# A change to a kernel

A Trainium2 kernel in raw Bass. Each change is traced through the code before it is run; then its result is given, and at the end why.

## The inputs

From the reference program:

~~~python
D_MODEL = 1024
BATCH = 1
SEQ = 256
DEPTH = 2
GRID_W = 64
CTX_LEN = 256
N_MIXERS = 2
N_HEADS = 16
HEAD_DIM = D_MODEL // N_HEADS
NA_KH = 8
NA_KW = 16
NA_QCB = NA_KW
NA_KCB = 2 * NA_KW
WA_KV_HEADS = 4
WA_GROUPS = N_HEADS // WA_KV_HEADS
WA_WINDOW = 128
WA_BLOCK = 128
D_FF = 2816
FFN_RES = 0.5
ROPE_BASE = 10000.0
N_MOD = 9
ALPHA = (2 * DEPTH) ** 0.25
BETA = (8 * DEPTH) ** -0.25
LN_EPS = 1e-5
NEG_INF = -1e30
N_NA_LAYERS = (DEPTH + 1) // 2
N_WA_LAYERS = DEPTH // 2
EPS = 1e-6
FFN_DIM = 1408
Q_BLOCK = 128
SB_HEADS = 4
SB_HEAD_DIM = 64
SB_WIDTH = SB_HEADS * SB_HEAD_DIM
ML_HEADS = 4
ML_HEAD_DIM = 128
ML_WIDTH = ML_HEADS * ML_HEAD_DIM
ML_CHUNK = 128
ML_CONV = 4
ML_FORGET_BIAS_LO = 3.0
ML_FORGET_BIAS_HI = 6.0
MLA_HEADS = 4
MLA_NOPE = 64
MLA_ROPE = 32
MLA_QK = MLA_NOPE + MLA_ROPE
MLA_V = 64
MLA_WIDTH = MLA_HEADS * MLA_V
MLA_Q_RANK = 256
MLA_KV_RANK = 128
ROPE_THETA = 10000.0
N_BRANCH = 3
N_IN = sum(w for _, w in SEGMENTS)
_drawn_inputs = setup_inputs
def setup_inputs(seed=0):
    out = dict(first_inputs(seed))
    for name, value in second_inputs(seed + 1).items():
        if name != "x":
            out[name + "_2"] = value
    return out
def setup_inputs(seed=0):
    import zlib
    import numpy as np
    out = dict(_drawn_inputs(seed))
    spreads = {}
    factors = {'b_mod': 4.81,
     'na_rpb': 8.0,
     'wa_sinks': 8.0,
     'ffn1_norm_2': 4.368,
     'mix_norm_2': 3.165,
     'ml_conv_b_2': 50.69,
     'ml_out_norm_2': 7.252,
     'mla_q_norm_2': 8.0,
     'mla_kv_norm_2': 8.0,
     'mla_q_gain_2': 8.0,
     'mla_k_gain_2': 8.0,
     'ffn2_norm_2': 5.486}
    for name, (base, spread) in spreads.items():
        noise = np.random.default_rng([zlib.crc32(name.encode()), seed]).standard_normal(out[name].shape)
        drawn = base * np.exp(spread * noise) if base else spread * noise
        out[name] = __import__('jax').numpy.asarray(drawn.astype(out[name].dtype))
    for name, factor in factors.items():
        out[name] = (out[name] * factor).astype(out[name].dtype)
    return out
~~~

## The kernel

This version passes the check below. Parts that the changes do not touch are left out, as marked.

~~~python
from contextlib import ExitStack
import numpy as np
import concourse.bass as bass
from concourse import mybir
P = 128
D = 1024
KC = D // P
S = 256
T2 = 2 * S
FF = 2816
HALF = FF // 2
FC = HALF // P
FF2 = 1408
NH = 16
HD = 64
# ... lines 16 to 26 left out
QK = 96
# ... lines 28 to 34 left out
AX = mybir.AxisListType
# ... lines 36 to 38 left out
    def up(self, label=None):
        self.n += 1
        if label is not None:
            self.book[(self.name, label)] = self.n
        return self.sem, 1
    def here(self):
        return self.sem, self.n
    def at(self, *label):
        label = label[0] if len(label) == 1 else label
        if (self.name, label) not in self.book:
            self.book.setdefault("missing", set()).add((self.name, label))
        return self.sem, self.book.get((self.name, label), 1)
def columns(*widths):
    at, out = 0, {}
# ... lines 53 to 73 left out
        at, n = cols[name]
# ... lines 75 to 130 left out
        for half in range(halves):
# ... lines 132 to 156 left out
def build(nc, A, book):
# ... lines 158 to 161 left out
    def sb(name, shape, dt=F32, scope=ctx, ahead=0):
        if ahead:
            scope.enter_context(nc.sbuf_tensor("ahead_of_" + name, [P, ahead // 4], F32))
        return scope.enter_context(nc.sbuf_tensor(name, shape, dt))
# ... lines 166 to 169 left out
    banks = ctx.enter_context(nc.psum_tensor("banks", [P, 8, 512], F32))
# ... lines 171 to 213 left out
    u2 = sb("u2", [P, KC, 2, S], F32R, scope=block2, ahead=384)
    u2hi, u2lo = u2[:, :, 0], u2[:, :, 1]
# ... lines 216 to 222 left out
    gate = sb("gate", [P, 6, S], scope=block2)
# ... lines 224 to 262 left out
        at, n = cols[name]
        return table[:, at:at + n]
    def vec2(l, name, k=0, n=1):
        at = VEC2[name][0] + k
# ... lines 267 to 271 left out
    product = sem("product_done")
    evicted = sem("product_evicted")
# ... lines 274 to 290 left out
    PE_, ACT_, DVE_, POOL_ = tally("pe_step"), tally("act_step"), tally("dve_step"), tally("pool_step")
# ... lines 292 to 302 left out
    after_norm = [ph for name, ph in phases.items() if name.endswith((".in0", ".q", ".z"))]
    split_early = {ph.u0 + 1 for ph in after_norm}
    def split_hi(act, u, it=None, early=False):
        if u >= n_units or (it is None and u in split_early and not early):
            return
        act.wait_ge(landed[u % 2], plus(16 * (u // 2 + 1), 16, it))
        if u >= 2:
            act.wait_ge(product, plus(2 * (u - 1), 4, it))
        act.copy(whi[u % 2][:, 0:unit_size[u]], raw[u % 2][:, 0:unit_size[u]]).then_inc(hi_done, 1)
    def split_lo(dve, u, it=None, early=False):
        if u >= n_units or (it is None and u in split_early and not early):
            return
        n = unit_size[u]
        dve.wait_ge(hi_done, plus(u + 1, 2, it))
        dve.tensor_tensor(wlo[u % 2][:, 0:n], raw[u % 2][:, 0:n], whi[u % 2][:, 0:n].bitcast(F32),
                          ALU.subtract).then_inc(lo_done, 1)
    def split_piece(u, piece):
        n = unit_size[u] // 2
        return slice(piece * n, (piece + 1) * n)
    def split_hi_piece(act, u, piece):
        a = split_piece(u, piece)
        if piece == 0:
            act.wait_ge(landed[u % 2], 16 * (u // 2 + 1))
            act.wait_ge(product, 2 * (u - 1))
        ins = act.copy(whi[u % 2][:, a], raw[u % 2][:, a])
        if piece:
            ins.then_inc(hi_done, 1)
        else:
            ins.then_inc(*ACT_.up(("first half hi", u)))
    def split_lo_piece(dve, u, piece):
        a = split_piece(u, piece)
        if piece:
            dve.wait_ge(hi_done, u + 1)
        else:
            dve.wait_ge(*ACT_.at("first half hi", u))
        ins = dve.tensor_tensor(wlo[u % 2][:, a], raw[u % 2][:, a], whi[u % 2][:, a].bitcast(F32), ALU.subtract)
        if piece:
            ins.then_inc(lo_done, 1)
        else:
            ins.then_inc(*DVE_.up(("first half lo", u)))
    def split_lo_half(dve, u, piece):
        a = split_piece(u, piece)
        dve.wait_ge(hi_done, u + 1)
        ins = dve.tensor_tensor(wlo[u % 2][:, a], raw[u % 2][:, a], whi[u % 2][:, a].bitcast(F32), ALU.subtract)
        if piece:
            ins.then_inc(lo_done, 1)
        else:
            ins.then_inc(*DVE_.up(("first half lo", u)))
    def sweep(e, ph, one, tail=0):
        first = min(2, ph.n)
        for i in range(first):
            one(ph.u0 + i, i, None)
        pairs = (ph.n - first - 1 - tail) // 2 if ph.n >= 8 else 0
        if pairs:
            with e.Fori(0, pairs) as it:
                for j in range(2):
                    one(ph.u0 + first + j, 2 * it + (first + j), it)
        for i in range(first + 2 * pairs, ph.n):
            one(ph.u0 + i, i, None)
    def start_unit(pe, u, it=None, per=2):
        pe.wait_ge(lo_done, plus(u + 1, per, it))
        if u >= 2:
            pe.wait_ge(evicted, plus(u - 1, per, it))
    def bank(u, half):
        return 2 * (u % 2) + half
    def cols(t, u, k, a, b):
        return t[u % 2][:, k * 256 + a:k * 256 + b]
    def in_blocks(ap):
        if ap.shape[-1] % 16:
            return ap
        return ap.rearrange("p (m l c) -> p l m c", l=4, c=4)
    def feature_major(pe, u, half, chunks, x_hi, x_lo, T, out=None, arrived=None):
        out = banks[:, bank(u, half), 0:T] if out is None else out
        out = in_blocks(out)
        for n, k in enumerate(chunks):
            if arrived is not None:
                pe.wait_ge(*arrived(k))
            w_hi, w_lo = cols(whi, u, k, half * P, half * P + P), cols(wlo, u, k, half * P, half * P + P)
            x, low = in_blocks(x_hi[:, k, 0:T]), in_blocks(x_lo[:, k, 0:T])
            pe.matmul(out, w_hi, x, start=(n == 0), stop=False)
# ... lines 383 to 388 stand in the diff
            if arrived is not None:
                pe.wait_ge(*arrived(k))
            w_hi, w_lo = cols(whi, u, k, half * P, half * P + P), cols(wlo, u, k, half * P, half * P + P)
            x = both(k)
            if n < len(chunks) - 1:
                pe.matmul(whole, w_hi, in_blocks(x), start=(n == 0), stop=False)
                pe.matmul(high, w_lo, in_blocks(x[:, 0:S]), start=False, stop=False)
            else:
                pe.matmul(high, w_lo, in_blocks(x[:, 0:S]), start=False, stop=False)
                mm = pe.matmul(whole, w_hi, in_blocks(x), start=False, stop=True)
        return mm
    def chunk_product(pe, u, half, k, x_hi, x_lo, T):
        out = in_blocks(banks[:, bank(u, half), 0:T])
        w_hi, w_lo = cols(whi, u, k, half * P, half * P + P), cols(wlo, u, k, half * P, half * P + P)
        x, low = in_blocks(x_hi[:, k, 0:T]), in_blocks(x_lo[:, k, 0:T])
        pe.matmul(out, w_hi, x, start=(k == 0), stop=False)
        pe.matmul(out, w_hi, low, start=False, stop=False)
        return pe.matmul(out, w_lo, x, start=False, stop=(k == KC - 1))
    PARTS = ((0, S), (S, T2))
    def part_product(pe, u, half, k, x_hi, x_lo, part, start, stop):
        a, b = PARTS[part]
        out = in_blocks(banks[:, bank(u, half), a:b])
        w_hi, w_lo = cols(whi, u, k, half * P, half * P + P), cols(wlo, u, k, half * P, half * P + P)
        x, low = in_blocks(x_hi[:, k, a:b]), in_blocks(x_lo[:, k, a:b])
        pe.matmul(out, w_hi, x, start=start, stop=False)
        pe.matmul(out, w_hi, low, start=False, stop=False)
        return pe.matmul(out, w_lo, x, start=False, stop=stop)
    def part_unit(pe, u, half, chunks, x_hi, x_lo, part):
        for k in range(chunks):
            mm = part_product(pe, u, half, k, x_hi, x_lo, part, k == 0, k == chunks - 1)
        return mm
    def out_in_parts_pe(pe, ph, chunks, x_hi, x_lo, s):
        u2, u3 = ph.u0 + 2, ph.u0 + 3
        for u in (u2, u3):
            start_unit(pe, u)
            for half in range(2):
                part_unit(pe, u, half, chunks, x_hi, x_lo, 0).then_inc(latent_product, 1)
        for cc in range(4, KC):
            pe.wait_ge(*DVE_.at("h part", s, cc, 0))
            part_unit(pe, u2 + (cc - 4) // 2, cc % 2, chunks, x_hi, x_lo, 1).then_inc(product, 1)
            if cc == 4:
                part_means_pe(pe, s, 0)
    def part_means_pe(pe, s, part):
        a, b = PARTS[part]
        for bank_, summed, last, ready, name in (
                (4 + 2 * part, sums[:, 0, a:b], h[:, KC - 1, a:b], h_ready(s, KC - 1, part), "mean"),
                (5 + 2 * part, sums[:, 1, a:b], squares[:, (KC - 1) % 2, a:b], ACT_.at("sq", s, KC - 1, part), "means")):
            pe.wait_ge(*POOL_.at("sum" if name == "mean" else "sq sum", s, KC - 2, part))
            pe.matmul(banks[:, bank_, a:b], c("mean1024"), summed, start=True, stop=False)
            pe.wait_ge(*ready)
            pe.matmul(banks[:, bank_, a:b], c("mean1024"), last, start=False, stop=True)\
                .then_inc(*PE_.up((name, s, part)))
    def first_latents_pe(pe, u, s):
        pe.wait_ge(*DVE_.at("first half lo", u))
        pe.wait_ge(evicted, u - 1)
        for k in range(KC):
            if k == KC // 2:
                pe.wait_ge(lo_done, u + 1)
            pe.wait_ge(*DVE_.at("u", s, k, 0))
            for half in range(2):
                mm = part_product(pe, u, half, k, uhi, ulo, 0, k == 0, k == KC - 1)
                if s == 4 and k == KC - 1:
                    mm.then_inc(product, 1)
            if k == (6 if s == 2 else 3):
                part_means_pe(pe, s, 1)
    def first_two_units_pe(pe, ph, s):
        u0, u1 = ph.u0, ph.u0 + 1
        first_latents_pe(pe, u0, s)
        start_unit(pe, u1)
        for half in range(2):
            part_unit(pe, u1, half, KC, uhi, ulo, 0)
        for k in range(KC):
            pe.wait_ge(*DVE_.at("u", s, k, 1))
            for half in range(2):
                mm = part_product(pe, u0, half, k, uhi, ulo, 1, k == 0, k == KC - 1)
                if k == KC - 1:
                    mm.then_inc(product, 1)
        for half in range(2):
            part_unit(pe, u1, half, KC, uhi, ulo, 1).then_inc(product, 1)
    UNREAD_PRODUCTS = 24
    WITH_SHIFT = S + 2
    def centred_first_unit(pe, ph, s):
# ... lines 471 to 476 left out
        for k in range(KC):
            pe.wait_ge(*DVE_.at("centred input", s, k))
            for half in range(2):
                mm = chunk_product(pe, u, half, k, uhi, ulo, WITH_SHIFT)
                if k == KC - 1:
                    mm.then_inc(product, 1)
            if k == 1:
                means_pe(pe, s, S)
    def first_unit(pe, ph, s, x_hi, x_lo, T):
        u = ph.u0
        start_unit(pe, u)
        for k in range(KC):
            pe.wait_ge(*DVE_.at("u", s, k))
            for half in range(2):
                mm = chunk_product(pe, u, half, k, x_hi, x_lo, T)
                if k == KC - 1:
                    mm.then_inc(product, 1)
# ... lines 494 to 514 left out
    def mod_load(pool, n, it=None):
# ... lines 516 to 528 left out
    def mod_products(dve, n, it=None, source=None, ready=None):
# ... lines 530 to 582 left out
    def start_units_pe(pe):
        def chunk(u, k):
            for half in range(2):
                mm = chunk_product(pe, u, half, k, uhi, ulo, T2)
                if k == KC - 1:
                    mm.then_inc(product, 1)
# ... lines 589 to 603 left out
        at = VEC1["b_mod"][0] + n
# ... lines 605 to 636 left out
    def vectors_dve(dve, chunks, *parts):
# ... lines 638 to 640 left out
        at = VEC1["b_mod"][0]
# ... lines 642 to 646 left out
        for what, s in zip(parts[0::2], parts[1::2]):
            l, j = s // 3, s % 3
            for v in range(2):
# ... lines 650 to 656 left out
                if what == "gate":
# ... lines 658 to 667 left out
    VECTORS_AFTER = {
        "L0.ffn0.in0": ((2, 3), ("gate", 0)), "L0.ffn0.in1": ((4, 5), ("in", 1, "gate", 1)),
        "L0.k": ((6, 7, 8), ("in", 2, "gate", 2)), "L0.ffn1.in0": ((9, 10), ("in", 3)),
        "L0.ffn1.in1": ((11, 12), ("gate", 3)), "L1.ffn0.in0": ((13, 14), ("in", 4, "gate", 4)),
        "L1.ffn0.in1": ((15, 16, 17), ("in", 5, "gate", 5, "in", 6))}
# ... lines 673 to 807 left out
    def layer_input_act(act, s, T, ready, scale, shift, x_hi, src=None):
        for cc in range(KC):
            if ready is not None:
                act.wait_ge(*ready(cc))
            x = h[:, cc] if src is None else src(cc)
# ... lines 813 to 866 left out
    def last_evicted(ph):
        return lambda cc: (DVE_.at("half of last unit", ph.u0) if cc == KC - 2 else (evicted, ph.u0 + cc // 2 + 1))
    def out_of(s):
        return phases[{1: "L0.ffn0.out1", 2: "L0.wo", 3: "L0.ffn1.out1", 4: "L1.ffn0.out1"}[s]]
    def h_ready(s, cc, part):
        u = out_of(s).u0 + cc // 2
        if cc < 4 or (part == 1 and cc % 2):
            return evicted, u + 1
        return DVE_.at("h part", s, cc, part)
    def add_part_dve(dve, s, cc, part, gated_by, ready):
        a, b = PARTS[part]
        u, half = out_of(s).u0 + cc // 2, cc % 2
        if part:
            dve.wait_ge(product, 2 * u + half + 1)
# ... lines 881 to 883 left out
        ins = dve.scalar_tensor_tensor(h[:, cc, a:b], banks[:, bank(u, half), a:b], gated_by(cc, part),
                                       h[:, cc, a:b], ALU.mult, ALU.add)
        if part and half:
            ins.then_inc(evicted, 1)
        else:
            ins.then_inc(*DVE_.up(("h part", s, cc, part)))
# ... lines 890 to 1024 left out
    def norm_in_parts_act(act, s):
        u0 = out_of(s).u0
        split_hi(act, u0 + 1)
        for i in range(2):
            split_hi(act, u0 + i + 2)
            for cc in (2 * i, 2 * i + 1):
                act.wait_ge(evicted, u0 + i + 1)
# ... lines 1032 to 1063 left out
        before = None if cc <= 4 else part
# ... lines 1065 to 1111 left out
    def folded_hi_act(act, s, cc):
        l, name = FOLDED[s]
        act.activation(u2hi[:, cc, 0:S], h[:, cc, 0:S], ACT.Identity, scale=vec2(l, name, cc))\
            .then_inc(*ACT_.up(("u hi", s, cc)))
    def folded_lo_dve(dve, s, cc):
        l, name = FOLDED[s]
        dve.wait_ge(*ACT_.at("u hi", s, cc))
        dve.scalar_tensor_tensor(u2lo[:, cc, 0:S], h[:, cc, 0:S], vec2(l, name, cc),
                                 u2hi[:, cc, 0:S].bitcast(F32), ALU.mult, ALU.subtract)\
# ... lines 1121 to 1130 left out
    def first_z_units_pe(pe, l, s):
        u0 = phases[f"M{l}.z"].u0
        for u in (u0, u0 + 1):
            start_unit(pe, u)
            for k in range(KC):
                pe.wait_ge(*DVE_.at("first", s, k))
                for half in range(2):
                    mm = chunk_product(pe, u, half, k, yhi, ylo, S)
                    if k == KC - 1:
                        mm.then_inc(product, 1)
# ... lines 1141 to 1144 left out
        for k in range(KC):
            pe.wait_ge(*DVE_.at("u", s, k))
            for tile in range(2):
                ts = slice(tile * P, tile * P + P)
                out = in_blocks(banks[:, bank(u, tile), 0:256])
                w, low = in_blocks(cols(whi, u, k, 0, 256)), in_blocks(cols(wlo, u, k, 0, 256))
                pe.matmul(out, u2hi[:, k, ts], w, start=(k == 0), stop=False)
                pe.matmul(out, u2hi[:, k, ts], low, start=False, stop=False)
                mm = pe.matmul(out, u2lo[:, k, ts], w, start=False, stop=(k == KC - 1))
                if k == KC - 1:
                    mm.then_inc(product, 1)
    def first_z_dve(dve, l, i):
        u, out, name = phases[f"M{l}.z"].u0 + i, (sbq, sbk)[i], ("sbq scaled", "sbk scaled")[i]
        for half in range(2):
            dve.wait_ge(product, 2 * u + half + 1)
            dve.tensor_tensor(out[:, half], banks[:, bank(u, half), 0:S], rstd[:, 0:S], ALU.mult)\
# ... lines 1161 to 1180 left out
    def last_norm1_act(act, s):
        rstd_act(act, s, S, True)
        act.wait_ge(*DVE_.at("vX", s))
        for cc in range(KC):
            act.wait_ge(*DVE_.at("n", s, cc))
            act.activation(u2hi[:, cc, 0:S], h[:, cc, 0:S], ACT.Identity, scale=vX1[:, cc:cc + 1],
# ... lines 1187 to 1207 left out
    def first_z_act(act, l):
        u = phases[f"M{l}.z"].u0
        act.wait_ge(*DVE_.at("sbq bias"))
        for half in range(2):
            act.wait_ge(*DVE_.at("sbq scaled", l, half))
            ins = act.activation(sbq[:, half], sbq[:, half], ACT.Identity, scale=HD ** -0.5, bias=vec2(l, "b_sbq", half))
        ins.then_inc(evicted, 1)
# ... lines 1215 to 1224 left out
    seen, at = {}, 0
# ... lines 1226 to 1234 left out
    folded_seen, at = {}, 0
# ... lines 1236 to 1254 left out
    def folded_in_dve(dve, name, s, buf):
        ph = phases[name]
        def one(u, i, it):
# ... lines 1258 to 1264 left out
            dve.wait_ge(product, plus(2 * u + 1, 4, it))
            if f >= 2:
                dve.wait_ge(f_split, plus(f - 1, 2, it))
            dve.tensor_tensor(buf["a"][:, u % 2, 0:S], banks[:, bank(u, 0), 0:S], rstd[:, 0:S], ALU.mult)                .then_inc(f_scaled, 1)
            dve.wait_ge(product, plus(2 * u + 2, 4, it))
            if name in SHIFTED:
                b = bank(u, 0)
                dve.tensor_copy(small[:, 2 * (u % 2):2 * (u % 2) + 2], banks[:, b:b + 2, S]).then_inc(f_shift, 1)
            dve.tensor_tensor(buf["full"][:, u % 2, 0:S], banks[:, bank(u, 1), 0:S], rstd[:, 0:S], ALU.mult)                .then_inc(evicted, 1)
            if u == ph.u0 and s != 7 and name != "L1.ffn1.in1":
                split_lo(dve, u + 2)
            dve.wait_ge(evicted, plus(u + 1, 2, it))
# ... lines 1277 to 1291 left out
    def ffn_in_pe(pe, name, s, T, x_hi, x_lo):
        ph = phases[name]
        centred = CENTRED_IN.get(name)
        def one(u, i, it):
# ... lines 1296 to 1308 left out
            for half in range(2):
                if name.startswith("L1.ffn1"):
                    feature_major(pe, u, half, range(KC), uhi, ulo, WITH_SHIFT).then_inc(product, 1)
                else:
                    feature_major(pe, u, half, range(KC), x_hi, x_lo, T).then_inc(product, 1)
        sweep(pe, ph, one)
    def ffn_in_act(act, name, T, buf):
        ph = phases[name]
        def one(u, i, it):
# ... lines 1318 to 1320 left out
            act.wait_ge(product, plus(2 * u + 1, 4, it))
            if u >= 2:
                act.wait_ge(evicted, plus(u - 1, 2, it))
            act.activation(buf["a"][:, u % 2, 0:T], banks[:, bank(u, 0), 0:T], ACT.Silu).then_inc(f_silu, 1)
            if T == S and (it is not None or u + 1 < ph.u0 + ph.n):
                split_hi(act, u + 2, it)
            act.wait_ge(evicted, plus(u + 1, 2, it))
            act.copy(buf["hi"][:, i, 0:T], buf["full"][:, u % 2, 0:T]).then_inc(f_hi, 1)
        sweep(act, ph, one, 2 if T == S else 0)
    def ffn_in_dve(dve, name, T, buf):
        ph = phases[name]
        def one(u, i, it):
# ... lines 1333 to 1335 left out
            dve.wait_ge(product, plus(2 * u + 2, 4, it))
# ... lines 1337 to 1339 left out
            dve.tensor_tensor(buf["full"][:, u % 2, 0:T], buf["a"][:, u % 2, 0:T], banks[:, bank(u, 1), 0:T],
                              ALU.mult).then_inc(evicted, 1)
# ... lines 1342 to 1351 left out
    def ffn_out_pe(pe, name, T, buf, s=None):
        ph, before = phases[name], seen[name.replace("out", "in")]
        for i in range(ph.n if s is None else 2):
            start_unit(pe, ph.u0 + i)
            for half in range(2):
                arrived = (lambda k: (f_split, before + k + 1)) if i + half == 0 else None
                if T == S and i < ph.n - 1:
                    mm = paired_tile(pe, ph.u0 + i, half, range(FC), buf["both"], arrived)
                else:
                    mm = feature_major(pe, ph.u0 + i, half, range(FC), buf["hi"], buf["lo"], T, arrived=arrived)
                mm.then_inc(product, 1)
        if s is not None:
            out_in_parts_pe(pe, ph, FC, buf["hi"], buf["lo"], s)
    def out_pe(pe, name, T, x_hi, x_lo, arrived, s=None, both=None):
        ph = phases[name]
        start_unit(pe, ph.u0)
        for k in range(KC):
            pe.wait_ge(*arrived(k))
            for half in range(2):
                mm = chunk_product(pe, ph.u0, half, k, x_hi, x_lo, T)
                if k == KC - 1:
                    mm.then_inc(product, 1)
        for i in range(1, ph.n if s is None else 2):
            start_unit(pe, ph.u0 + i)
            for half in range(2):
                if both is not None and i < ph.n - 1:
                    mm = paired_tile(pe, ph.u0 + i, half, range(KC), both)
                else:
                    mm = feature_major(pe, ph.u0 + i, half, range(KC), x_hi, x_lo, T)
                mm.then_inc(product, 1)
        if s is not None:
            out_in_parts_pe(pe, ph, KC, x_hi, x_lo, s)
    def out_act(act, name, s=None, T=None):
# ... lines 1385 to 1387 left out
        for i in range(ph.n):
# ... lines 1389 to 1392 left out
            if s in FOLDED or s in FIRST_FOLDED:
# ... lines 1394 to 1404 left out
                elif i == ph.n - 1:
# ... lines 1406 to 1418 left out
    def out_dve(dve, name, T, gated_by, ready, s=None):
        ph = phases[name]
        for i in range(2 if s in (1, 2, 3, 4) else ph.n):
# ... lines 1422 to 1429 left out
            for half in range(2):
                cc = 2 * i + half
                dve.wait_ge(product, 2 * u + half + 1)
                if ready is not None:
                    dve.wait_ge(*ready(cc))
                if T == S and in_pairs(name, i):
                    dve.scalar_tensor_tensor(h[:, cc, 0:S], banks[:, bank(u, half), S:2 * S], gated_by(cc, 0),
                                             h[:, cc, 0:S], ALU.mult, ALU.add).then_inc(*DVE_.up())
                    dve.wait_ge(*DVE_.here())
                for kind, a, b in kinds(T):
                    ins = dve.scalar_tensor_tensor(h[:, cc, a:b], banks[:, bank(u, half), a:b], gated_by(cc, kind),
                                                   h[:, cc, a:b], ALU.mult, ALU.add)
                if half == 0 and i == ph.n - 1:
                    ins.then_inc(*DVE_.up(("half of last unit", ph.u0)))
            ins.then_inc(evicted, 1)
# ... lines 1445 to 1467 left out
        after = dict(s=s + 1, T=T)
# ... lines 1469 to 1546 left out
                    p0, a = tile["at"]
# ... lines 1548 to 1592 left out
    def attention_max_dve(dve, tag, steps, n):
# ... lines 1594 to 1596 left out
        if tiles[0]["added"] is None:
            dve.tensor_reduce(lowest, banks[:, b:b + 2, 0:w], AX.X, ALU.min).then_inc(*DVE_.up((tag, "max", n, 1)))
            return
        if tag == "L0":
            dve.tensor_reduce(of_rest, banks[:, b:b + 2, S:w], AX.X, ALU.min).then_inc(*DVE_.up())
# ... lines 1602 to 1678 left out
    def qkv_pe(pe, tag, s, Tq):
        for what, T in (("q", Tq), ("k", T2)):
# ... lines 1681 to 1685 left out
            elif what == "q":
                first_latents_pe(pe, ph.u0, s)
                first = 1
            elif Tq == S:
                for k in range(KC):
                    pe.wait_ge(*DVE_.at("u", s, k, 1))
            for i in range(first, ph.n):
                start_unit(pe, ph.u0 + i)
                for half in range(2):
                    feature_major(pe, ph.u0 + i, half, range(KC), uhi, ulo, T).then_inc(product, 1)
# ... lines 1696 to 1700 left out
        for i in range(ph.n):
            u = ph.u0 + i
            start_unit(pe, u)
            for tile in range(4):
                if i == ph.n - 1:
                    before_v_tile_pe(pe, tag, tile)
                out = banks[:, bank(u, tile // 2), (tile % 2) * 256:(tile % 2) * 256 + 256]
                mm = token_major(pe, u, out, tile, 0, 256, uhi, ulo)
                if tile % 2:
                    mm.then_inc(product, 1)
        before_v_tile_pe(pe, tag, 4)
    def before_v_tile_pe(pe, tag, tile):
        if tag == "L0":
            if tile == 0:
                scores_pe(pe, tag, na_steps(), 0)
            if tile == 2:
                pe.wait_ge(evicted, phases["L0.v"].u0 + 3)
# ... lines 1718 to 1724 left out
        if tile == 4:
            pe.wait_ge(evicted, phases["L1.v"].u0)
            scores_pe(pe, tag, wa_steps(), 1)
    def qkv_act(act, tag, Tq):
        for what, T, dst, scale in (("q", Tq, qT, -HD ** -0.5), ("k", T2, kT, 1.0)):
            ph = phases[f"{tag}.{what}"]
            ahead = tag == "L1" and what == "q"
            for i in range(ph.n):
# ... lines 1733 to 1739 left out
                for half in range(2):
                    act.wait_ge(product, 2 * u + half + 1)
                    ins = act.activation(dst[:, 2 * i + half, 0:T], banks[:, bank(u, half), 0:T], ACT.Copy, scale=scale)
                ins.then_inc(evicted, 1)
# ... lines 1744 to 1748 left out
        for i in range(ph.n):
# ... lines 1750 to 1753 left out
            for half in range(2):
# ... lines 1755 to 1759 left out
                act.wait_ge(product, 2 * u + half + 1)
                ins = act.copy(vv[:, 2 * half:2 * half + 2, i * 256:(i + 1) * 256],
                               banks[:, bank(u, half), :].rearrange("p (t n) -> p t n", t=2))
                if tag == "L1" and half == 0:
                    rotated_hi_act(act, (9,))
            ins.then_inc(evicted, 1)
# ... lines 1766 to 1789 left out
    def qkv_done(e, tag):
        ph = phases[f"{tag}.v"]
        e.wait_ge(evicted, ph.u0 + ph.n)
# ... lines 1793 to 1809 left out
    def wa_rope_pe(pe, chunks):
        for j in chunks:
            pe.wait_ge(evicted, phases["L1.q"].u0 + j // 2 + 1)
# ... lines 1813 to 1853 left out
    def z_evicted(e, l, i):
        e.wait_ge(evicted, phases[f"M{l}.z"].u0 + i + 1)
# ... lines 1856 to 2097 left out
    def ml_maxima_dve(dve, l):
        tt, up = dve.tensor_tensor, DVE_.up
# ... lines 2100 to 2103 left out
        dve.tensor_reduce(slot(RMAX), rows, AX.X, ALU.max).then_inc(*up())
        tt(wb, rows, causal, ALU.add).then_inc(*up())
        dve.wait_ge(*DVE_.here())
        dve.tensor_reduce(slot(M_), wb, AX.X, ALU.max).then_inc(*up())
# ... lines 2108 to 2137 left out
        tt, up = dve.tensor_tensor, DVE_.up
# ... lines 2139 to 2365 left out
    def mla_max_dve(dve, l, n):
# ... lines 2367 to 2376 left out
        dve.tensor_reduce(small[:, i:i + 2], banks[:, late(l, n % 2), :].rearrange("p (a b) -> p a b", a=2)[:, :, 0:w],
                          AX.X, ALU.max, negate=True).then_inc(*DVE_.up(("mla max", l, n)))
# ... lines 2379 to 2391 left out
    def first_gate_pe(pe, l, half, chunks):
# ... lines 2393 to 2396 left out
        for k in chunks:
            w_hi, w_lo = cols(whi, u, k, half * P, half * P + P), cols(wlo, u, k, half * P, half * P + P)
            x, low = in_blocks(u2hi[:, k, 0:S]), in_blocks(u2lo[:, k, 0:S])
# ... lines 2400 to 2402 left out
        if chunks[-1] == KC - 1:
            mm.then_inc(product, 1)
    def gate_columns(l, tile):
        return banks[:, bank(phases[f"M{l}.z"].u0 + Z_KV, 1), 256 + 8 * tile:264 + 8 * tile]
    def gate_rows_pe(pe, l):
# ... lines 2408 to 2410 left out
        mm.then_inc(*PE_.up(("gate rows", l)))
    def gate_columns_dve(dve, l):
        dve.wait_ge(evicted, phases[f"M{l}.z"].u0 + Z_KV)
        dve.wait_ge(*PE_.at("gate rows", l))
        for tile in range(2):
            ins = dve.tensor_copy(iff[:, tile], gate_columns(l, tile))
        ins.then_inc(evicted, 1)
    def mix_pe(pe, l, s):
        ph = phases[f"M{l}.z"]
        for i in range(ph.n):
# ... lines 2421 to 2429 left out
            elif i in (Z_MLV, Z_MLV + 1):
                for tile in range(2):
                    token_major(pe, u, banks[:, bank(u, tile), 0:256], tile, 0, 256, u2hi, u2lo)\
                        .then_inc(product, 1)
            else:
                for half in range(2):
                    feature_major(pe, u, half, range(KC), u2hi, u2lo, S).then_inc(product, 1)
# ... lines 2437 to 2487 left out
    def mix_act(act, l):
        ph = phases[f"M{l}.z"]
        for i in range(ph.n):
# ... lines 2491 to 2522 left out
            if i:
                act.wait_ge(evicted, u)
            for half in range(2):
                ps = banks[:, bank(u, half), 0:S]
                act.wait_ge(product, 2 * u + half + 1)
                if i == 1:
                    act.wait_ge(*DVE_.at("sbk scaled", l, half))
                    ins = act.activation(sbk[:, half], sbk[:, half], ACT.Identity, bias=vec2(l, "b_sbk", half))
                elif i == Z_KV and half == 0:
                    ins = act.activation(ckv, ps, ACT.Identity, bias=vec2(l, "b_ckv"))
                elif i == Z_KV:
                    ins = act.activation(kr[0:QK, :], banks[0:QK, bank(u, 1), 0:S], ACT.Identity,
                                         bias=vec2(l, "b_kr")[0:QK])
                elif i < Z_CQ:
                    cc = 2 * (i - Z_CONV) + half
                    ins = act.activation(conv_in[:, cc, 3:], ps, ACT.Identity, bias=vec2(l, "b_mlqk", cc))
                elif i == Z_CQ:
                    ins = act.activation(cq[:, half], ps, ACT.Identity, bias=vec2(l, "b_cq", half))
                else:
                    cc = 2 * (i - Z_OSIG) + half
                    ins = act.activation(osig[:, cc], ps, ACT.Sigmoid, bias=vec2(l, "b_mlo", cc))
            if i == Z_KV:
                ins.then_inc(*ACT_.up(("kr", l)))
            else:
                ins.then_inc(evicted, 1)
# ... lines 2548 to 2567 left out
    def mix_dve(dve, l):
        ph = phases[f"M{l}.z"]
        for i in range(ph.n):
# ... lines 2571 to 2602 left out
            if i in (2, Z_MLV, Z_MLV + 1):
                dve.wait_ge(evicted, u)
            if i in (2, Z_MLV, Z_MLV + 1):
                for tile in range(2):
                    dst = sbv[:, tile, :] if i == 2 else mlv[:, tile, (i - Z_MLV) * 256:(i - Z_MLV + 1) * 256]
                    at = ROW2["b_sbv"][0] if i == 2 else ROW2["b_mlv"][0] + (i - Z_MLV) * 256
                    dve.wait_ge(product, 2 * u + tile + 1)
                    ins = dve.tensor_tensor(dst, banks[:, bank(u, tile), 0:256], rows2[:, l, at:at + 256], ALU.add)
                ins.then_inc(evicted, 1)
        ml_scores_dve(dve, l)
        mla_k_dve(dve, l)
        mla_max_dve(dve, l, 0)
        mla_max_dve(dve, l, 1)
        mla_probs_dve(dve, l, 0)
        ml_sum_dve(dve, l)
        ml_den_dve(dve, l)
        mla_probs_dve(dve, l, 1)
        ml_ss_dve(dve, l)
        mla_max_dve(dve, l, 2)
        ml_h_dve(dve, l)
        mla_max_dve(dve, l, 3)
        mla_probs_dve(dve, l, 2)
        ml_y_dve(dve, l, 0)
        mla_probs_dve(dve, l, 3)
        split_lo(dve, phases[f"M{l}.merge"].u0 + 1)
        ml_y_dve(dve, l, 1)
        ml_y_lo_dve(dve, l, 0)
        split_lo(dve, phases[f"M{l}.merge"].u0 + 2)
        ml_y_lo_dve(dve, l, 1)
        mla_y_dve(dve, l)
    def mix_pool(pool, l):
        ph = phases[f"M{l}.ffn0.out0"]
        pool.wait_ge(evicted, ph.u0 + ph.n)
        pool.dma_start(w_q[:], A["mla_wq_up"][l]).then_inc(mla_loaded, 16)
        pool.dma_start(w_kv[:], A["mla_wkv_up"][l]).then_inc(mla_loaded, 16)
        pool.memset(conv_in[:, :, 0:3], 0.0).then_inc(*POOL_.up(("conv pad", l)))
    def merge_waits(pe, l):
        for r in range(2):
            pe.wait_ge(*DVE_.at("sb y", l, r))
            pe.wait_ge(*DVE_.at("ml y done", l, r))
    rope_angle, rope_turns = silu_a2[0:QK, 0, :], silu_a2[0:QK, 1, :]
    rope_reduced = (hidden2[0:QK, 0, :], hidden2[0:QK, 1, :])
    TURN, MAGIC = 2 * np.pi, float(1.5 * 2 ** 23)
    TURN_1 = float(np.float32(6.28125))
    TURN_2 = float(np.float32(np.round((TURN - TURN_1) * 2 ** 21) / 2 ** 21))
    TURN_3 = float(np.float32(TURN - TURN_1 - TURN_2))
    def rope_angles_dve(dve):
        dve.wait_ge(block2_loaded, 16 * N_BLOCK2)
        dve.tensor_copy(rope_angle, positions[:]).then_inc(*DVE_.up())
        for l in range(2):
            b = vec2(l, "b_sbq", 0, 2)
            dve.tensor_scalar(b, b, HD ** -0.5, None, ALU.mult).then_inc(*DVE_.up("sbq bias"))
        dve.wait_ge(*DVE_.here())
        dve.tensor_scalar(rope_angle, rope_angle, c("inv_freq")[0:QK], None, ALU.mult).then_inc(*DVE_.up("angles"))
    def rope_reduce_dve(dve, j):
        quarter, r, turns, up = 0.25 * j, rope_reduced[j], rope_turns, DVE_.up
        dve.wait_ge(*DVE_.at("angles") if j == 0 else DVE_.at("reduced", 0))
        dve.tensor_scalar(turns, rope_angle, float(1 / TURN), quarter, ALU.mult, ALU.add).then_inc(*up())
        dve.wait_ge(*DVE_.here())
        dve.tensor_scalar(turns, turns, MAGIC, None, ALU.add).then_inc(*up())
        dve.wait_ge(*DVE_.here())
        dve.tensor_scalar(turns, turns, MAGIC, None, ALU.subtract).then_inc(*up())
        dve.wait_ge(*DVE_.here())
        dve.scalar_tensor_tensor(r, turns, -TURN_1, rope_angle, ALU.mult, ALU.add).then_inc(*up())
        for x in (TURN_2, TURN_3):
            dve.wait_ge(*DVE_.here())
            dve.scalar_tensor_tensor(r, turns, -x, r, ALU.mult, ALU.add).then_inc(*up())
        dve.wait_ge(*DVE_.here())
        dve.tensor_scalar(r, r, float(quarter * TURN), 3.1415925, ALU.add, ALU.min).then_inc(*up())
        dve.wait_ge(*DVE_.here())
        dve.tensor_scalar(r, r, -3.1415925, None, ALU.max).then_inc(*up(("reduced", j)))
    def rope_tables_act(act):
        act.wait_ge(*DVE_.at("reduced", 1))
        act.activation(rope_s[:], rope_reduced[0], ACT.Sin).then_inc(*ACT_.up())
        act.activation(rope_c[:], rope_reduced[1], ACT.Sin).then_inc(*ACT_.up("rope tables"))
    def merge_pe(pe, l):
        ph = phases[f"M{l}.merge"]
        for i in range(1, ph.n):
            u = ph.u0 + i
            start_unit(pe, u)
            if i == 2:
                pe.wait_ge(*DVE_.at("mla y", l))
            if i == 3:
# ... lines 2686 to 2692 stand in the diff
                feature_major(pe, u, half, range(2, 6), yhi, ylo, S, out=banks[:, b, S:2 * S])
                feature_major(pe, u, half, range(6, 8), yhi, ylo, S, out=banks[:, 4 + half, 0:S])\
                    .then_inc(product, 1)
    def merged_act(act, l, g):
        for half in range(2):
            act.wait_ge(*POOL_.at("merged", l, g, half))
            act.copy(mhi[:, 2 * g + half, :], gated[:, half, 0, :]).then_inc(*ACT_.up(("merged hi", l, g, half)))
    def merge_act(act, l):
        ph = phases[f"M{l}.merge"]
        for i in range(ph.n):
            u, g, j = ph.u0 + i, i // 4, i % 4
            if i > 1:
                split_hi(act, u + 1)
            if j == 1 and g:
                merged_act(act, l, g - 1)
            if j == 3:
                continue
# ... lines 2710 to 2720 stand in the diff
        for half in range(2):
            if half and g == 3:
                split_lo_half(dve, phases[f"M{l}.wo"].u0 + 1, 0)
            dve.wait_ge(*ACT_.at("merged hi", l, g, half))
            dve.tensor_tensor(mlo[:, 2 * g + half, :], gated[:, half, 0, :],
                              mhi[:, 2 * g + half, :].bitcast(F32), ALU.subtract)\
                .then_inc(*DVE_.up(("merged lo", l, 2 * g + half)))
    def merge_dve(dve, l):
        ph = phases[f"M{l}.merge"]
        for i in range(ph.n):
            u, g, j = ph.u0 + i, i // 4, i % 4
            if i > 1:
                split_lo(dve, u + 1)
# ... lines 2734 to 2741 stand in the diff
                dve.wait_ge(product, 2 * u + half + 1)
                for b in range(3):
                    src = banks[:, bank(u, half), b * S:(b + 1) * S] if b < 2 else banks[:, 4 + half, 0:S]
                    ins = dve.tensor_tensor(gated[:, half, b, :], gate[:, 2 * b + half, :], src, ALU.mult)
                    if b < 2 or half == 0:
                        ins.then_inc(*DVE_.up(("gated", l, g, half)))
                    else:
                        ins.then_inc(evicted, 1)
        merged_dve(dve, l, 3)
        split_lo_half(dve, phases[f"M{l}.wo"].u0 + 1, 1)
    def merge_pool(pool, l):
        ph = phases[f"M{l}.merge"]
        for g in range(4):
            for half in range(2):
                if half == 0:
                    pool.wait_ge(*DVE_.at("gated", l, g, 0))
                else:
                    pool.wait_ge(evicted, ph.u0 + 4 * g + 4)
                pool.tensor_tensor(gated[:, half, 0, :], gated[:, half, 0, :], gated[:, half, 1, :], ALU.add)\
                    .then_inc(*POOL_.up())
                pool.wait_ge(*POOL_.here())
                pool.tensor_tensor(gated[:, half, 0, :], gated[:, half, 0, :], gated[:, half, 2, :], ALU.add)\
                    .then_inc(*POOL_.up(("merged", l, g, half)))
    def store_output(sp):
        ph = phases["M1.ffn1.out0"]
        for i in range(ph.n - 1):
            sp.wait_ge(evicted, ph.u0 + i + 1)
            sp.dma_start(A["out"][:, 2 * i:2 * i + 2], h[:, 2 * i:2 * i + 2, 0:S]).then_inc(stored, 16)
        sp.wait_ge(*DVE_.at("half of last unit", ph.u0))
        sp.dma_start(A["out"][:, KC - 2:KC - 1], h[:, KC - 2:KC - 1, 0:S]).then_inc(stored, 16)
        sp.wait_ge(evicted, n_units)
        sp.dma_start(A["out"][:, KC - 1:KC], h[:, KC - 1:KC, 0:S]).then_inc(stored, 16)
        sp.wait_ge(stored, 16 * (ph.n + 1))
    block = ctx.enter_context(nc.Block())
    @block.sync
    def _(sp):
        start_loads(sp)
        for name, ph in phases.items():
            sweep_loads(sp, ph)
        store_output(sp)
    @block.tensor
    def _(pe):
        start_units_pe(pe)
        block1_ffn("pe", pe, "L0.ffn0", 0, T2)
        qkv_pe(pe, "L0", 1, T2)
        qkv_done(pe, "L0")
        attention_pe(pe, "L0", na_steps())
        out_pe(pe, "L0.wo", T2, uhi, ulo, lambda k: DVE_.at("L0", "out", k), 2)
        block1_ffn("pe", pe, "L0.ffn1", 2, T2)
        block1_ffn("pe", pe, "L1.ffn0", 3, T2)
        qkv_pe(pe, "L1", 4, S)
        qkv_done(pe, "L1")
        attention_pe(pe, "L1", wa_steps())
        out_pe(pe, "L1.wo", S, uhi, ulo, lambda k: DVE_.at("L1", "out", k))
        block1_ffn("pe", pe, "L1.ffn1", 5, S)
        for l in range(2):
            s = 7 + 3 * l
            ffn_in_pe(pe, f"M{l}.ffn0.in0", s, S, u2hi, u2lo)
            ffn_out_pe(pe, f"M{l}.ffn0.out0", S, NARROW)
            mix_pe(pe, l, s + 1)
            merge_pe(pe, l)
            out_pe(pe, f"M{l}.wo", S, mhi, mlo, lambda k: DVE_.at("merged lo", l, k),
                   both=lambda k: m2[:, k].rearrange("p a b -> p (a b)"))
            ffn_in_pe(pe, f"M{l}.ffn1.in0", s + 2, S, u2hi, u2lo)
            ffn_out_pe(pe, f"M{l}.ffn1.out0", S, NARROW)
    @block.scalar
    def _(act):
        start_act(act)
        block1_ffn("act", act, "L0.ffn0", 0, T2)
        qkv_act(act, "L0", T2)
        act.wait_ge(mod_done, MODS_BEFORE_ATTENTION)
        attention_act(act, "L0", na_steps(), uhi, 2)
        norm_in_parts_act(act, 2)
        block1_ffn("act", act, "L0.ffn1", 2, T2)
        block1_ffn("act", act, "L1.ffn0", 3, T2)
        qkv_act(act, "L1", S)
        attention_act(act, "L1", wa_steps(), uhi, 1)
        out_act(act, "L1.wo", 5, S)
        rstd_act(act, 5, S, True)
        block1_ffn("act", act, "L1.ffn1", 5, S)
        last_norm1_act(act, 6)
        for dst, src in ((k2, "const2"), (rows2, "rows2"), (positions, "positions")):
            act.dma_start(dst[:], A[src]).then_inc(block2_loaded, 16)
        for l in range(2):
# ... lines 2826 to 2829 left out
            norm2_act(act, s + 1, l, "mix_norm", u2hi)
# ... lines 2831 to 2837 left out
    def _(dve):
# ... lines 2839 to 2851 left out
        for l in range(2):
# ... lines 2853 to 2856 left out
            norm2_dve(dve, s + 1, l, "mix_norm", u2hi, u2lo)
# ... lines 2858 to 2893 left out
def lay_out(a):
# ... lines 2895 to 2929 left out
    GATES = 3240
# ... lines 2931 to 2937 left out
    gates = w[..., GATES:].reshape(2, D, 3, 4, 256)
    ups = np.concatenate([n["w_up_sb_2"], n["w_up_ml_2"], n["w_up_mla_2"]], 1).reshape(2, D, 4, 256)
    for l in range(2):
        for j in range(4):
            merge += [gates[l, :, br, j] for br in range(3)] + [ups[l, :, j]]
# ... lines 2943 to 2979 left out
~~~

## The check

Each version is built for the chip and then run in the instruction-level simulator with its race detector on. The run must end, and the outputs must be finite and agree with the reference within bounds. A version can fail by a data race, a semaphore race, a deadlock, NaN or inf, wrong values, a read of memory that it has not written, or a refusal by the build. The simulator fills memory that was never written with NaN and refuses most reads of bytes that still belong to an earlier tile.

## Change 1, to the kernel above

~~~diff
--- before.py
+++ after.py
@@ -383,6 +383,8 @@
             pe.matmul(out, w_hi, low, start=False, stop=False)
             mm = pe.matmul(out, w_lo, x, start=False, stop=(n == len(chunks) - 1))
         return mm
+    def both_u2(k):
+        return u2[:, k].rearrange("p a b -> p (a b)")
     def paired_tile(pe, u, half, chunks, both, arrived=None):
         high, whole = in_blocks(banks[:, bank(u, half), 0:S]), in_blocks(banks[:, bank(u, half), 0:2 * S])
         for n, k in enumerate(chunks):
@@ -2686,7 +2688,7 @@
                 merge_waits(pe, l)
             for half in range(2):
                 if i % 4 < 3:
-                    feature_major(pe, u, half, range(KC), u2hi, u2lo, S).then_inc(product, 1)
+                    paired_tile(pe, u, half, range(KC), both_u2).then_inc(product, 1)
                     continue
                 b = bank(u, half)
                 feature_major(pe, u, half, range(0, 2), yhi, ylo, S, out=banks[:, b, 0:S])
@@ -2710,11 +2712,21 @@
             if j == 0 and g:
                 act.wait_ge(evicted, u)
             for half in range(2):
-                act.wait_ge(product, 2 * u + half + 1)
-                src = banks[:, bank(u, half), 0:S] if i else banks[:, 5, half * S:(half + 1) * S]
+                if i:
+                    if half:
+                        act.wait_ge(evicted, u + 1)
+                    else:
+                        act.wait_ge(*DVE_.at("gate joined", l, i))
+                    src = gate[:, 2 * j + half, :]
+                else:
+                    act.wait_ge(product, 2 * u + half + 1)
+                    src = banks[:, 5, half * S:(half + 1) * S]
                 ins = act.activation(gate[:, 2 * j + half, :], src, ACT.Sigmoid,
                                      bias=vec2(l, "b_gates", 8 * j + 2 * g + half))
-            ins.then_inc(evicted, 1)
+            if i == 0:
+                ins.then_inc(evicted, 1)
+            elif j == 2:
+                ins.then_inc(*ACT_.up(("gates", l, g)))
         split_hi(act, phases[f"M{l}.wo"].u0 + 1)
         merged_act(act, l, 3)
     def merged_dve(dve, l, g):
@@ -2734,8 +2746,18 @@
             if j == 1 and g:
                 merged_dve(dve, l, g - 1)
             if j < 3:
+                for half in range(2 if i else 0):
+                    b = bank(u, half)
+                    dve.wait_ge(product, 2 * u + half + 1)
+                    dve.wait_ge(evicted, u)
+                    ins = dve.tensor_reduce(gate[:, 2 * j + half, :], banks[:, b, :].rearrange("p (a b) -> p b a", a=2),
+                                            AX.X, ALU.add)
+                    if half:
+                        ins.then_inc(evicted, 1)
+                    else:
+                        ins.then_inc(*DVE_.up(("gate joined", l, i)))
                 continue
-            dve.wait_ge(evicted, u)
+            dve.wait_ge(*ACT_.at("gates", l, g))
             if g:
                 dve.wait_ge(*DVE_.at("merged lo", l, 2 * g - 1))
             for half in range(2):
~~~

### Trace

1. Hunks, in order.
   - Hunk 1 adds `both_u2(k)`, a `[P, 512]` view of `u2[:, k]`.
   - Hunk 2 makes the gate units of `merge_pe` (i%4<3, i≥1) call `paired_tile`, so each fills columns 0:512 of `banks[:, bank(u, half)]`; `product` still rises once per half.
   - Hunk 3 makes `merge_act`, for i≥1, apply the sigmoid in place on `gate`. It waits on "gate joined" or `evicted`. It raises `evicted` only at i=0, and raises `("gates", l, g)` at j=2.
   - Hunk 4 makes `merge_dve` join the bank halves with `tensor_reduce` into `gate`, raising "gate joined" and then `evicted`. Unit j=3 now waits for "gates" instead of `evicted, u`.

2. Shape of the new view. `u2` is `[P, KC, 2, S]`, with hi at index 0 and lo at index 1. `u2[:, k]` is `[P, 2, 256]`, and "p (a b)" gives 512 contiguous elements, hi first. In `paired_tile`, `x[:, 0:S]` is therefore u2hi. Dtype is F32R throughout, as in the `u2hi`/`u2lo` operands it replaces. Moving width is 512 and output is 512 fp32, which is exactly one 2 KiB bank; the Trainium skill's PSUM page allows that per matmul.

3. Do the sums cover the same terms? For k=0: `pe.matmul(whole, w_hi, in_blocks(x), start=(n == 0), ...)` gives columns 0:256 = w_hi·hi and 256:512 = w_hi·lo; then `high` adds w_lo·hi onto columns 0:256. A middle k=3 adds the same three products. At k=7 `high` comes first, and `whole` comes last with stop=True. Only the first matmul starts, and it covers the whole bank, so no bits are left clear under a later add. Left half plus right half equals the old three-term product. `in_blocks` permutes output and moving operand alike (m=32 for 512, m=16 for 256), so every element keeps its own column.

4. Is the product count honest? The returned `mm` is the last matmul issued, and the tensor-engine page says matmuls complete in program order. One increment per half remains, so every `2 * u + half + 1` threshold holds.

5. Does the wider write destroy something in columns 256:512 of banks 0 to 3? `start_unit` waits `evicted, u - 1`, so unit u-2 of the same parity is evicted. For i=2 and i=3, `mla y` and `merge_waits` come first too. Unit j=3 also fills both halves of its bank, and its evicting DVE reads precede its `evicted`. At i=1 the definition of `late` and the MLA placement are left out, so their exact banks cannot be read. The old i=1 product already started a group and wrote in these same banks behind the same waits, and bank conflicts go by bank and quadrant rather than column. No printed line puts live data in that half, so this stays an open residue.

6. The join operand. `banks[:, b, :].rearrange("p (a b) -> p b a", a=2)` is `[P, 256, 2]` with steps 1 and 256. `AX.X` reduces the last dim, giving `[P, 256]`, matching `gate[:, 2 * j + half, :]`. There is one PSUM input, an fp32 sum, and an SBUF output of F32 by the `sb` default. VectorE may read PSUM. Legal.

7. First trips, with u0 the merge base.
   - i=0: DVE's range is empty. ACT waits for product 2·u0+1 and 2·u0+2, reads bank 5, and raises `evicted` to u0+1.
   - i=1: DVE waits product 2·u0+3 and `evicted` ≥ u0+1, then joins half 0 into gate slot 2 and raises "gate joined" (l,1). Half 1 goes into slot 3 and raises `evicted` to u0+2. ACT waits for those two events in that order and runs the sigmoid in place.
   - i=2: the same with slots 4 and 5. `evicted` reaches u0+3, and ACT's last sigmoid raises "gates" (l,0).
   - i=3: ACT continues after its split. DVE waits "gates" (l,0). ACT is strict FIFO, so the sigmoids of slots 0 to 5 precede it. DVE then raises `evicted` to u0+4.
   One rise per unit, as before.

8. Can two increments of `evicted` meet one wait? At i=1 DVE first waits for ACT's u0+1. After that all merge rises come from DVE in order, and ACT only waits. DVE's explicit `evicted, u` before each join keeps the sequence. Closed.

9. Does DVE overwrite gate slots still in use? At i=4 (g=1) the join writes slots 0 and 1. Their last readers were DVE's own multiplications at i=3, and `evicted, u` with u=u0+4 is met only when the last of those has completed. Their ACT writer preceded "gates" (l,0). i=5 and i=6 follow the same way. The last group, i=12 to 15, repeats it, as does layer 1. ACT's read after DVE's write is guarded by "gate joined" for half 0, and by `evicted, u + 1` for half 1.

10. Removing `dve.wait_ge(evicted, u)` at j=3: what did it guard? It guarded ACT's finished gates, now covered by "gates", and the earlier units' evictions, which from i=1 on are DVE's own. `merged lo` still guards `gated`.

11. Is there a cycle? Take i=5.
    - ACT: `split_hi(u+1)` needs product 2u, that is unit i=4. That needs `lo_done` of unit 4, split by DVE at i=3, and `evicted` of unit 2. Then `merged_act(0)` needs POOL, which waits `evicted` u0+4, already raised at i=3.
    - DVE: `split_lo(u+1)` needs that hi split, and `merged_dve(0)` needs "merged hi". Then the join needs unit 5's product, whose low weights were split at i=4. ACT's sigmoid waits for the join.
    Every edge points backward. For i=2, DVE's split of u0+3 needs ACT past i=1, which needs only DVE's i=1 join. At i=15, ACT finished "gates" at i=14. For i=1 and i=2 the low splits are issued in `mix_dve`. No cycle.

12. Labels. `DVE_.up(("gate joined", l, i))` and `DVE_.at("gate joined", l, i)` form the same tuple. "gate joined" is raised for i%4<3 with i≥1, exactly where ACT asks. "gates" is raised for g=0 to 3, each asked once. `both_u2` takes k as `paired_tile` calls it.

13. Bank 5 reuse. i=3 writes bank 4+half after `evicted` ≥ u0+2, which includes ACT's i=0 read of bank 5. At i=7 it waits for u0+6, past DVE's read at i=3. Joins read banks 0 to 3 while PE writes the other parity, or the other half's bank. No shared bank.

14. Weighing. No fault appears in the printed lines. The riskiest new access is DVE's write of `gate` in place of ACT's. It is closed by `dve.wait_ge(evicted, u)` before it and by `dve.wait_ge(*ACT_.at("gates", l, g))` before its reuse. The residue is the unseen placement of MLA data near unit i=1. The forecast is that the version passes.

Verdict before the run: it passes the check (chance of passing: 86 in 100).

### Result

The version passed the check. It also gave the right result on a Trainium2 chip.

## Why change 1 passed

A near version failed with a semaphore race:

~~~text
SemaphoreRace: DVE (I-21640) increments semaphore 105:product_evicted from 175 to 176 and is not ordered after PE (I-10295)'s wait for it >= 175, which can be met by Activation (I-16648) (incremented it to 175) and also by this update: on hardware the wait may pass after either.
~~~

From that version to this one:

~~~diff
--- before.py
+++ after.py
@@ -2750,4 +2750,5 @@
                     b = bank(u, half)
                     dve.wait_ge(product, 2 * u + half + 1)
+                    dve.wait_ge(evicted, u)
                     ins = dve.tensor_reduce(gate[:, 2 * j + half, :], banks[:, b, :].rearrange("p (a b) -> p b a", a=2),
                                             AX.X, ALU.add)
~~~

The most fragile place is the first handover of `evicted`. ACT raises it for unit i=0 (`if i == 0:` with `ins.then_inc(evicted, 1)`), and the new DVE join raises it at i=1.

PE's `start_unit` for i=2 waits `evicted, u - 1`. DVE's join at i=1 otherwise waits only for `product, 2 * u + half + 1`, which PE raises before reaching that wait, and which says nothing about ACT having read bank 5.

`dve.wait_ge(evicted, u)` makes DVE wait for ACT's rise, so only ACT can bring the count to u0+1.

The near version lacked that line. Its message names DVE's step from 175 to 176, ACT's step to 175, and PE's wait for >= 175 that either could meet. That fits u0+1 = 175; the pairing with the i=1 join, ACT's i=0 rise and the i=2 `start_unit` is likely, as the message does not print the lines.

The deciding rule comes from the message: an increment must not be able to meet a wait meant for another engine's increment. In the kernel before the change ACT raised `evicted` at i=1 too, in order on one engine, and DVE's rise at i=3 stood behind `dve.wait_ge(evicted, u)`.

The trace in hindsight. The forecast was right. Step 8 decided it: "At i=1 DVE first waits for ACT's u0+1", and later merge rises come from DVE in order. Step 7 supplies the counts, which recount correctly: ACT to u0+1, then DVE to u0+2, u0+3 and u0+4. Step 5 left the placement behind `late` open because those lines are left out; the simulator run reported no conflict there, and the chip run gave the right result. Step 11's cycle check also stands, since the run ended.

To carry over. When increments of a shared counting semaphore move from one engine to another, check that each new increment is ordered after the previous engine's increments or after the wait that counts them, since a wait on another semaphore such as `product` need not order the two increments.
